# A change to a kernel

A Trainium2 kernel in raw Bass. Each change is traced through the code before it is run; then its result is given, and at the end why.

## The inputs

From the reference program:

~~~python
D_MODEL = 2048
BATCH = 1
SEQ = 256
DEPTH = 1
CHUNK = 64
HEAD_DIM = 128
SWA_Q_HEADS = 8
SWA_KV_HEADS = 2
WINDOW = 128
WINDOW_CHUNKS = WINDOW // CHUNK
SB_HEADS = 8
SB_BLOCK = 128
DN_HEADS = 8
DN_CONV = 4
SWA_Q_W = SWA_Q_HEADS * HEAD_DIM
SWA_KV_W = SWA_KV_HEADS * HEAD_DIM
SB_W = SB_HEADS * HEAD_DIM
DN_W = DN_HEADS * HEAD_DIM
IN_WIDTHS = (SWA_Q_W, SWA_KV_W, SWA_KV_W,
             SB_W, SB_W, SB_W,
             3 * DN_W, DN_HEADS, DN_HEADS, DN_W,
             D_MODEL, D_MODEL, D_MODEL)
N_IN = sum(IN_WIDTHS)
N_GROUPS = 4
EXPERTS_PER_GROUP = 8
N_EXPERTS = N_GROUPS * EXPERTS_PER_GROUP
TOP_K = 2
D_EXPERT = 512
MOE_BLOCK = 128
PLE_DIM = 256
kernel_name = "hybrid_swa_stickbreak_gdn_hiermoe"
~~~

The reference program's inputs, by name, type and shape:

~~~text
x: float32 [1, 256, 2048]
p: float32 [1, 1, 256, 256]
mix_norm: float32 [1, 2048]
w_in: float32 [1, 2048, 14864]
swa_q_norm: float32 [1, 128]
swa_k_norm: float32 [1, 128]
swa_sinks: float32 [1, 8]
sb_q_norm: float32 [1, 128]
sb_k_norm: float32 [1, 128]
dn_conv: float32 [1, 4, 3072]
dn_a_log: float32 [1, 8]
dn_dt_bias: float32 [1, 8]
dn_out_norm: float32 [1, 128]
w_branch_a: float32 [1, 1024, 2048]
w_branch_b: float32 [1, 1024, 2048]
w_branch_c: float32 [1, 1024, 2048]
w_out: float32 [1, 2048, 2048]
ffn_norm: float32 [1, 2048]
w_group: float32 [1, 2048, 4]
b_group: float32 [1, 4]
w_router: float32 [1, 2048, 32]
b_router: float32 [1, 32]
w_e_gate: float32 [1, 32, 2048, 512]
w_e_up: float32 [1, 32, 2048, 512]
w_e_down: float32 [1, 32, 512, 2048]
ple_norm: float32 [1, 2048]
w_ple_gate: float32 [1, 2048, 2048]
w_ple_proj: float32 [1, 256, 2048]
~~~

## The kernel

This version passes the check below. Parts that the changes do not touch are left out, as marked.

~~~python
import concourse.bass as bass
from concourse import mybir
from contextlib import ExitStack
F32 = mybir.dt.float32
F32R = mybir.dt.float32r
I32 = mybir.dt.int32
ALU = mybir.AluOpType
ACT = mybir.ActivationFunctionType
AX = mybir.AxisListType
ds = bass.ds
P = 128
D = 2048
KT = D // P
S = 256
TT = S // P
CH = 64
NCH = S // CH
NH = 8
# ... lines 19 to 21 left out
GATE = 8720
N_IN = GATE + 3 * D
NE, NG, EPG = 32, 4, 8
# ... lines 25 to 28 left out
HS = P ** -0.5
EPS = 1e-6
BIG = 1e30
F_NGC, F_BETA, F_BEG, F_KD, F_SINK, F_EGL, F_CONV = 0, 2, 4, 6, 8, 9, 13
NF = 25
# ... lines 34 to 39 stand in the diff
    ctx = ExitStack()
    with ctx:
        def sb(name, shape, dt=F32):
            return ctx.enter_context(nc.sbuf_tensor(name, shape, dt))
        sems = {}
        base = {name: (group, i) for group, names in (
            ("pool_step", ("iota", "ident", "consts")),
            ("pe_step", ("rows_bc", "abT", "ab_tok", "ksw_ss", "vT", "gc", "logits", "counts", "slots", "pT_mm")),
            ("act_step", ("x_rms", "abT_sb", "ksw_sq", "ksw_rt", "v_raw", "vt_sw", "ab_sp", "gc_exp", "egl", "x1_rms", "gexps",
                          "x3_rms")),
            ("dve_step", ("eps", "rb", "kT_sw", "ab_v", "g", "gc_sb", "maxes", "chosen", "windows", "jobs", "sel",
# ... lines 51 to 64 stand in the diff
                sems[name] = ctx.enter_context(nc.semaphore(name))
            return sems[name]
        def event(name, n):
            name, before = base.get(name, (name, 0))
            return sem(name), n + before
        ring_at = -(-nc.sbuf_base // 32) * 32
        ring = sb("ring", [P, 24576])
        x_tok_at = -(-nc.sbuf_base // 32) * 32
        x_tok = sb("x_tok", [P, TT, D])
        xnT_at = -(-nc.sbuf_base // 32) * 32
        xnT = sb("xnT", [P, KT, S])
        mo_at = -(-nc.sbuf_base // 32) * 32
# ... lines 77 to 83 stand in the diff
        nBb = hp[:, 2048:4096].rearrange("p (h s) -> p h s", h=NH)
        slot = [ring[:, 2048 * s:2048 * s + 2048].rearrange("p (t n) -> p t n", t=KT) for s in range(8)]
        arenas = [[ring, 16384, 24576], [mo, 0, 4096]]
        def tmp(n):
            for a in arenas:
# ... lines 89 to 94 left out
        za, sp, am, smx, pT = (tmp(384) for _ in range(5))
# ... lines 96 to 107 left out
        sm = sb("sm", [P, 16])
        head = sb("head", [P, NF, NH])
# ... lines 110 to 117 left out
        ident, ones, nones, negL, upper, capdn, nmask, cumc, sufc = (
            sb(n, [P, P]) for n in ("ident", "ones", "nones", "negL", "upper", "capdn", "nmask", "cumc", "sufc"))
# ... lines 120 to 133 left out
        tail = mo[:, KT * (NSLOT + WIN):10240]
# ... lines 135 to 138 left out
        ysb = raw_dn[:, :, :].rearrange("p a b -> p (a b)")[:, 0:512]
        pple = xnT[:, :, :].rearrange("p t s -> p (t s)").rearrange("p (t n) -> p t n", t=TT)
        h_tok = hp[:, :].rearrange("p (t k c) -> p t k c", t=TT, k=KT)
        x_n = hp[:, :].rearrange("p (t n) -> p t n", t=TT)
# ... lines 143 to 149 stand in the diff
        wl = [nc.alloc_sbuf_tensor_at(f"wl{p}", [P, KT, P], F32R, offset=ring_at + 8192 * p) for p in range(PAIRS)]
        h_hi = nc.alloc_sbuf_tensor_at("h_hi", [P, TT, KT, P], F32R, offset=xnT_at)
        h_lo = nc.alloc_sbuf_tensor_at("h_lo", [P, TT, KT, P], F32R, offset=hp_at)
        sel = nc.alloc_sbuf_tensor_at("sel", [P, TT, NSLOT], F32R, offset=mo_at + 4 * KT * (NSLOT + WIN))
        x3h = nc.alloc_sbuf_tensor_at("x3h", [P, KT, S], F32R, offset=mo_at + 4 * 4096)
        x3l = nc.alloc_sbuf_tensor_at("x3l", [P, KT, S], F32R, offset=hp_at)
# ... lines 156 to 169 stand in the diff
        bank = [ctx.enter_context(nc.psum_tensor(f"bank{i}", [P, 512], F32)) for i in range(8)]
        ab_psum = bank[6][:, 64:96].rearrange("p (t n) -> p t n", t=TT)
        w_in_v = w_in.rearrange("a (t p) n -> p (a t) n", p=P)
        w_br_v = [w.rearrange("a (t p) n -> p (a t) n", p=P) for w in (w_branch_a, w_branch_b, w_branch_c)]
        w_out_v = w_out.rearrange("a (t p) n -> p (a t) n", p=P)
# ... lines 175 to 185 left out
        def _(sp):
            sp.dma_start(x_tok[:], x.rearrange("a (t p) n -> p (a t) n", p=P)).then_inc(sem("x_in"), 16)
            sp.dma_start(ng[:], mix_norm.rearrange("a (t p) -> p (a t)", p=P)).then_inc(sem("ng_in"), 16)
            for s, c in enumerate((SWK, SWK + P)):
                sp.dma_start(slot[s], w_in_v[:, :, c:c + P]).then_inc(sem(f"full{s}"), 16)
            small = [(abw[:], w_in_v[:, :, DNAB:DNAB + 16]),
# ... lines 192 to 203 left out
            for i, (to, of) in enumerate(small):
                sp.dma_start(to, of).then_inc(sem("small_in"), 16)
            assert len(small) == SMALL
            for s, c in enumerate((SWV, SWV + P)):
                sp.dma_start(slot[2 + s], w_in_v[:, :, c:c + P]).then_inc(sem(f"full{2 + s}"), 16)
            for s in range(8):
                sp.wait_ge(*event("tile_mm", s + 1))
                sp.dma_start(slot[s % PAIRS], w_in_v[:, :, ds(tile_cols(s, 0), P)]).then_inc(sem(f"full{s % PAIRS}"), 16)
            with sp.Fori(1, NH) as h:
                for s in range(8):
# ... lines 214 to 249 stand in the diff
                sp.dma_start(pin[:, j, :], p.rearrange("l a (t p) n -> p (l a t) n", p=P)[:, j, :]).then_inc(sem("p_in"), 16)
            sp.dma_start(wpp[:], wpp_v).then_inc(sem("p_in"), 16)
            with sp.Fori(1, NE) as e:
                for i in range(6):
# ... lines 254 to 261 left out
            for j in range(NPL):
                for t in range(TT):
                    sp.wait_ge(*event("result", 2 * j + t + 1))
                    sp.dma_start(out_v[:, t, j * PN:j * PN + PN], x_tok[:, t, j * PN:j * PN + PN])\
# ... lines 266 to 268 left out
        def _(pool):
            sel_ = pool.affine_select
            pool.iota(ioi, pattern=[[1, NSLOT + WIN]], base=0, channel_multiplier=0)
            pool.memset(ident[:], 0.0)
# ... lines 273 to 277 left out
            pool.drain()
            pool.tensor_copy(iota[:], ioi).then_inc(sem("iota"), 1)
            sel_(out=ident[:], in_=ident[:], compare_op=ALU.not_equal, fill=1.0, base=0, pattern=[[-1, P]],
                 channel_multiplier=1).then_inc(sem("ident"), 1)
            sel_(out=negL[:], in_=nones[:], compare_op=ALU.is_ge, fill=0.0, base=0, pattern=[[-1, P]], channel_multiplier=1)
            sel_(out=upper[:], in_=ones[:], compare_op=ALU.is_gt, fill=0.0, base=0, pattern=[[1, P]], channel_multiplier=-1)
            for b in (0, 2):
                sel_(out=capsb[:, b, :], in_=capsb[:, b, :], compare_op=ALU.is_gt, fill=-BIG, base=0,
                     pattern=[[1, P]], channel_multiplier=-1)
            sel_(out=capdn[:], in_=capdn[:], compare_op=ALU.is_ge, fill=-BIG, base=0, pattern=[[1, P]], channel_multiplier=-1)
            sel_(out=nmask[:], in_=nones[:], compare_op=ALU.is_gt, fill=0.0, base=0, pattern=[[1, P]], channel_multiplier=-1)
            sel_(out=cumc[:], in_=ones[:], compare_op=ALU.is_ge, fill=0.0, base=0, pattern=[[1, P]], channel_multiplier=-1)
            sel_(out=sufc[:], in_=ones[:], compare_op=ALU.is_gt, fill=0.0, base=0, pattern=[[-1, P]], channel_multiplier=1)
            pool.drain()
# ... lines 292 to 294 left out
            pool.drain()
            pool.memset(sufc[CH:P, 0:CH], 0.0)
            pool.memset(masksw[CH:P, 1, CH:P], -BIG)
            pool.drain()
            pool.memset(masksw[0:CH, 0, CH:P], -BIG)
            pool.memset(masksw[0:CH, 2, CH:P], -BIG)
            pool.drain()
            pool.memset(masksw[:, 1, 0:CH], -BIG)
            pool.tensor_scalar(desc[:, 0:NG], iota[:, 0:NG], -1.0, float(NG), ALU.mult, ALU.add)
            pool.tensor_scalar(desc[:, NG:NG + NE], iota[:, 0:NE], -1.0, float(NE), ALU.mult, ALU.add)
            pool.tensor_scalar(thr[:], iota[0:NE, 0:8], float(WIN), float(WIN), ALU.mult, ALU.add)
            pool.drain().then_inc(sem("consts"), 1)
            def lo(p, t):
                pool.wait_ge(*event("w_hi", t + 1))
                pool.tensor_tensor(wl[p][:], slot[p], wh[p][:], ALU.subtract).then_inc(sem("w_lo"), 1)
            lo(0, 0)
            for i in range(8):
                t, k = i // 4, 4 * (i % 4)
                pool.wait_ge(*event("x_hi", i + 1))
                pool.tensor_tensor(xl[:, k:k + 4, t * P:t * P + P], xnT[:, k:k + 4, t * P:t * P + P],
                                   xh[:, k:k + 4, t * P:t * P + P], ALU.subtract).then_inc(sem("x_lo"), 1)
            lo(1, 1)
            pool.wait_ge(*event("small_in", 16 * SMALL))
            pool.tensor_copy(abh[:], abw)
            pool.drain()
            pool.tensor_tensor(abl[:], abw, abh[:], ALU.subtract).then_inc(sem("ab_parts"), 1)
            lo(2, 2)
            lo(3, 3)
            for s in range(8):
                lo(s % PAIRS, PRO + s)
# ... lines 325 to 336 stand in the diff
                    .then_inc(sem("h_lo"), 1)
            def ple_lo(j):
                pool.wait_ge(*event("p_hi", j + 1))
                pool.tensor_tensor(pll[j % 4][:], pl_slot[j % 4], plh[j % 2][:], ALU.subtract).then_inc(sem("p_lo"), 1)
            ple_lo(0)
            ple_lo(1)
            for i in range(8):
                t, k = i // 4, 4 * (i % 4)
                pool.wait_ge(*event("x3_hi", i + 1))
                pool.tensor_tensor(x3l[:, k:k + 4, t * P:t * P + P], x3T[:, k:k + 4, t * P:t * P + P],
                                   x3h[:, k:k + 4, t * P:t * P + P], ALU.subtract).then_inc(sem("x3_lo"), 1)
# ... lines 348 to 350 left out
        def _(pe):
            mm = pe.matmul
            pe.wait_ge(*event("ident", 1))
            def transposes(src, ready, evac, base):
                for i in range(8):
                    t, k = i // 4, 4 * (i % 4)
                    if i % 4 == 0:
                        pe.wait_ge(*event(ready, base // 4 + t + 1))
                    if i >= 4:
                        pe.wait_ge(*event(evac, base + i - 3))
                    for j in range(4):
                        m = pe.transpose(bank[2 + i % 4][:, j * P:j * P + P], src(t, k + j), ident[:])
                    m.then_inc(sem(evac + "_in"), 1)
            transposes(lambda t, k: x_n[:, t, k * P:k * P + P], "x_n", "xnT", 0)
            def tile(to, p, t, part=0, parts=1):
                steps = [(wh[p], x_, k) for k in range(KT) for x_ in (xh, xl)] + [(wl[p], xh, k) for k in range(KT)]
                n = len(steps) // parts
                if part == 0:
                    pe.wait_ge(*event("w_hi", t + 1))
                for i in range(part * n, part * n + n):
                    w_, x_, k = steps[i]
                    if i == 2 * KT:
                        pe.wait_ge(*event("w_lo", t + 1))
                    m = mm(to, w_[:, k, :], x_[:, k, :], start=(i == 0), stop=(i == len(steps) - 1))
                return m
            pe.wait_ge(*event("x_lo", 8))
            for g in range(2):
                tile(bank[0][:, g * S:g * S + S], g, g).then_inc(sem("tile_mm"), 1)
# ... lines 379 to 382 left out
            for i, (w_, x_) in enumerate(((abh, xh), (abh, xl), (abl, xh))):
# ... lines 384 to 391 left out
            for g in range(2):
                tile(bank[1][:, g * S:g * S + S], 2 + g, 2 + g).then_inc(sem("tile_mm"), 1)
# ... lines 394 to 408 left out
            def dense(h, q):
                s = q // 4
                if q % 4 == 0 and not (isinstance(h, int) and 8 * h + s < 2):
                    pe.wait_ge(*event("raw", 8 * h + s - 1))
                m = tile(bank[s % 2][:, 0:S], s % PAIRS, 8 * h + s + PRO, q % 4, 4)
                if q % 4 == 3:
                    m.then_inc(sem("tile_mm"), 1)
            def mix(m, n, dense):
# ... lines 417 to 505 left out
                for c in range(NCH):
                    t, r0 = c // 2, CH * (c % 2)
                    r = slice(r0, r0 + CH)
                    cc = slice(c * CH, c * CH + CH)
# ... lines 510 to 530 left out
                pe.wait_ge(*event("dn_osq", n))
                mm(bank[2][:, 0:S], ones[:], sq_dn[:, 0:S], start=True, stop=True).then_inc(sem("dn_oss"), 1)
            pe.wait_ge(*event("kT_sw", 1))
            pe.wait_ge(*event("v_raw", 1))
            for q in range(32):
# ... lines 536 to 578 stand in the diff
                for k in range(KT):
                    m = mm(bank[6][:, t * 36:t * 36 + 36], xnT[:, k, t * P:t * P + P], wr[:, k, :],
                           start=(k == 0), stop=(k == KT - 1))
            m.then_inc(sem("logits"), 1)
            pe.wait_ge(*event("chosen", 1))
# ... lines 584 to 595 left out
            mm(bank[2][:, 64:96], nwb, ident[0:NE, 0:NE], start=True, stop=True).then_inc(sem("slots"), 1)
# ... lines 597 to 612 left out
            def window(v, full, last):
                pe.wait_ge(*event("xw", v))
                pe.wait_ge(*event("hidden", v))
                for i, b in ((0, 0), (1, 0), (2, 1), (3, 1)):
                    pe.wait_ge(*event(f"mfull{i}", full))
                    for k in range(8):
                        for j in range(4):
# ... lines 620 to 622 left out
                            if last and i == 2 and k == 0 and j == 0:
# ... lines 624 to 637 left out
                pe.transpose(bank[2][:, S:S + P], hh, ident[:]).then_inc(sem("hT_mm"), 1)
                pe.wait_ge(*event("hidT", v))
                for i in range(2):
                    pe.wait_ge(*event(f"mfull{4 + i}", full))
# ... lines 642 to 650 left out
            def expert(e, e1):
                more = pe.value_load(jobs[0:1, 0, ds(e, 1)], min_val=0, max_val=7)
# ... lines 653 to 660 left out
            more = pe.value_load(jobs[0:1, 0, NE - 1:NE], min_val=0, max_val=7)
            w0 = pe.value_load(jobs[0:1, 1, NE - 1:NE], min_val=0, max_val=64)
            for t in range(TT):
                combine(w0 + more + 2, t).then_inc(sem("c_mm"), 1)
# ... lines 665 to 680 left out
            for i in range(NPL * TT):
                j, t = i // TT, i % TT
                b, rows_ = bank[4 + (i + 2) % 4][:, 0:PN], slice(t * P, t * P + P)
                if t == 0:
                    pe.wait_ge(*event("p_hi", j + 1))
# ... lines 686 to 691 left out
                if t == 0:
                    pe.wait_ge(*event("p_lo", j + 1))
# ... lines 694 to 703 left out
        def _(act):
            def f(out, in_, func, **kw):
                return act.activation(out, in_, func, **kw)
            def load_exp_ln():
                act.add_instruction(mybir.InstLoadActFuncSet(act_func_set_id=EXP_LN_SET, name=nc.get_next_instruction_name(),
                                                             engine=mybir.EngineType.Activation))
            def inverse_root(to, of, scale):
                f(to, of, ACT.Ln, scale=scale, bias=epsb[:, 0:1])
                act.drain()
                return f(to, to, ACT.Exp, scale=-0.5)
            load_exp_ln()
            def mean_squares(ready):
                for t in range(TT):
                    f(dump, x_tok[:, t, :], ACT.Square, accum_out=rs2[:, t:t + 1])
                    act.drain()
                inverse_root(rs2[:, 4:6], rs2[:, 0:2], 1.0 / D).then_inc(sem(ready), 1)
            act.wait_ge(*event("x_in", 16))
            act.wait_ge(*event("eps", 1))
            mean_squares("x_rms")
            def hi(h, s):
                p, before = s % PAIRS, 0 if isinstance(h, int) and h < 0 else 1 + 2 * h + s // PAIRS
                act.wait_ge(*event(f"full{p}", 16 * (before + 1)))
                f(wh[p][:], slot[p], ACT.Copy).then_inc(sem("w_hi"), 1)
            hi(-1, 0)
            hi(-1, 1)
            for i in range(8):
                t, k = i // 4, 4 * (i % 4)
                act.wait_ge(*event("xnT", i + 1))
                f(xh[:, k:k + 4, t * P:t * P + P], xnT[:, k:k + 4, t * P:t * P + P], ACT.Copy).then_inc(sem("x_hi"), 1)
# ... lines 733 to 735 left out
            f(abT[0:16, :], bank[7][0:16, 0:S], ACT.Copy).then_inc(sem("abT_sb"), 1)
            act.wait_ge(*event("tile_mm", 2))
            f(sq_sb, bank[0][:], ACT.Square).then_inc(sem("ksw_sq"), 1)
# ... lines 739 to 742 left out
            act.wait_ge(*event("tile_mm", 4))
            f(sq_dn, bank[1][:], ACT.Copy).then_inc(sem("v_raw"), 1)
            act.wait_ge(*event("vT", 1))
            f(vt_sw, bank[3][:].rearrange("p (g n) -> p g n", g=2), ACT.Copy).then_inc(sem("vt_sw"), 1)
# ... lines 747 to 750 left out
            act.drain()
            f(gt[:, 1, :], gt[:, 1, :], ACT.Exp, scale=-1.0)
            act.drain()
# ... lines 754 to 758 left out
            for i in range(0, 8, 2):
# ... lines 760 to 762 left out
                act.drain().then_inc(sem("Gb"), 1)
            f(head[:, F_EGL:F_EGL + 4, :], Gb.rearrange("p h (c s) -> p c h s", c=NCH)[:, :, :, CH - 1], ACT.Exp)\
                .then_inc(sem("egl"), 1)
            def evacuate(s, h):
                to = (raw_dn[:, 0, 3:], raw_dn[:, 1, 3:], raw_dn[:, 2, 3:], raw_v, raw_sb[:, 0, :], raw_sb[:, 1, :],
                      raw_z, raw_sw)[s]
                act.wait_ge(*event("tile_mm", 8 * h + s + PRO + 1))
                f(to, bank[s % 2][:, 0:S], ACT.Copy).then_inc(sem("raw"), 1)
            def mix(n, evac, hi, sigmoid_conv):
                act.drain()
                f(sq_sb, raw_sb[:, :, :].rearrange("p a s -> p (a s)"), ACT.Square).then_inc(sem("sb_sq"), 1)
                act.wait_ge(*event("dn_silu", n))
                f(sq_dn, cv[:, 0:2 * S], ACT.Square).then_inc(sem("dn_sq"), 1)
                f(sq_sw, raw_sw, ACT.Square).then_inc(sem("sw_sq"), 1)
# ... lines 777 to 780 left out
                act.wait_ge(*event("head", n))
# ... lines 782 to 787 left out
                f(v_sb, bank[5][:, 0:S].rearrange("p (t n) -> p t n", t=TT), ACT.Copy).then_inc(sem("sb_v"), 1)
# ... lines 789 to 792 left out
                act.drain()
                f(za, za, ACT.Exp, scale=-1.0)
                act.drain()
# ... lines 796 to 798 left out
                f(eG, Gb[:, ds(n - 1, 1), :].rearrange("p a s -> p (a s)"), ACT.Exp).then_inc(sem("dn_eg"), 1)
# ... lines 800 to 810 left out
                f(smx[:, P:3 * P], smx[:, P:3 * P], ACT.Exp, bias=sm[:, 3:4], accum_out=sm[:, 5:6])
                f(sm[:, 6:8], sm[:, 2:4], ACT.Exp, bias=hs[:, F_SINK:F_SINK + 1]).then_inc(sem("sw_exp"), 1)
# ... lines 813 to 816 left out
                f(pm, bank[7][:, 0:S], ACT.Copy).then_inc(sem("dn_roundp"), 1)
                act.wait_ge(*event("sw_prT", n))
                f(pT, bank[4][:, 0:384], ACT.Copy).then_inc(sem("sw_pT"), 1)
                hi(5)
                for r in range(5):
                    act.wait_ge(*event("dn_sqr", 6 * n - 5 + r))
                    f(pm, bank[7][:, 0:S], ACT.Copy).then_inc(sem("dn_roundp"), 1)
                    if r == 0:
                        act.wait_ge(*event("sw_av", n))
                        f(outs[:, 0, ds(n - 1, 1), :].rearrange("p a s -> p (a s)"), bank[5][:, 0:S], ACT.Copy)\
                            .then_inc(sem("sw_out"), 1)
                    if r == 3:
                        hi(6)
                    if r == 4:
                        f(ez, raw_z, ACT.Sigmoid).then_inc(sem("z_sig"), 1)
                        sigmoid_conv()
                    if r == 2:
                        evac(3)
                        act.wait_ge(*event("sb_av", n))
                        f(outs[:, 1, ds(n - 1, 1), :].rearrange("p a s -> p (a s)"), bank[5][:, S:2 * S], ACT.Copy)\
                            .then_inc(sem("sb_out"), 1)
                act.wait_ge(*event("dn_w", n))
                f(nwT, bank[7][:, 0:S], ACT.Copy, scale=-1.0).then_inc(sem("dn_nw"), 1)
                evac(4)
                hi(7)
                evac(5)
                hi(8)
# ... lines 844 to 846 left out
                f(sq_dn[:, 0:S], bank[4][:, 0:S], ACT.Square).then_inc(sem("dn_osq"), 1)
                hi(9)
# ... lines 849 to 851 left out
            def conv_sig(n):
                act.wait_ge(*event("dn_conv", n))
                f(ex, cv, ACT.Sigmoid).then_inc(sem("dn_sig"), 1)
            for s in range(8):
                hi(0, s + 2)
                evacuate(s, 0)
                if s == 5:
# ... lines 859 to 887 stand in the diff
            inverse_root(rs2[:, 4:6], rs2[:, 0:2], 1.0 / D).then_inc(sem("x1_rms"), 1)
            act.wait_ge(*event("logits", 1))
            for t in range(TT):
                f(h_hi[:, t, :, :], h_tok[:, t, :, :], ACT.Copy).then_inc(sem("h_hi"), 1)
            act.wait_ge(*event("maxes", 1))
            f(rsm[:, 8, :], rsm[:, 7, :], ACT.Exp)
            for t in range(TT):
                f(lg[:, t, 0:NG], lg[:, t, 0:NG], ACT.Exp, bias=rsm[:, 6, t:t + 1], accum_out=rsm[:, 9, t:t + 1])
            act.drain().then_inc(sem("gexps"), 1)
            for k in range(1, KT, 2):
                act.wait_ge(*event("gather_mm", k + 1))
                act.wait_ge(*event("gathered", k))
                f(xs[:, k, 0:NSLOT], bank[2 + k % 4][:], ACT.Copy, scale=ngf[:, k:k + 1]).then_inc(sem("gathered"), 1)
            def window(v):
                act.wait_ge(*event("gate_mm", v))
                f(eg, bank[0][:, 0:P], ACT.Sigmoid).then_inc(sem("gate_sig"), 1)
                act.wait_ge(*event("swT_mm", v))
                f(swT, bank[2][:, 0:S].rearrange("p (t n) -> p t n", t=TT), ACT.Copy).then_inc(sem("swT"), 1)
                act.wait_ge(*event("hT_mm", v))
                f(hT, bank[2][:, S:S + P], ACT.Copy).then_inc(sem("hidT"), 1)
                act.wait_ge(*event("y_mm", v))
                f(ysb, bank[3][:], ACT.Copy).then_inc(sem("y"), 1)
            act.wait_ge(*event("jobs", 1))
            with act.Fori(0, NE) as e:
                more = act.value_load(jobs[0:1, 0, ds(e, 1)], min_val=0, max_val=7)
                w0 = act.value_load(jobs[0:1, 1, ds(e, 1)], min_val=0, max_val=64)
                with act.Fori(0, more + 1) as w:
                    window(w0 + w + 1)
                act.drain().then_inc(sem("mused5"), 1)
            def ple_hi(j):
                act.wait_ge(*event(f"plfull{j % 4}", 16 * (j // 4 + 1)))
                f(plh[j % 2][:], pl_slot[j % 4], ACT.Copy).then_inc(sem("p_hi"), 1)
            ple_hi(0)
            ple_hi(1)
            load_exp_ln()
            act.wait_ge(*event("x2_all", 1))
            mean_squares("x3_rms")
            for i in range(8):
                t, k = i // 4, 4 * (i % 4)
                act.wait_ge(*event("x3T", i + 1))
                f(x3h[:, k:k + 4, t * P:t * P + P], x3T[:, k:k + 4, t * P:t * P + P], ACT.Copy).then_inc(sem("x3_hi"), 1)
            for i in range(NPL * TT):
# ... lines 930 to 933 left out
                f(pe_e[i % 2], bank[4 + (i + 2) % 4][:, 0:PN], ACT.Sigmoid).then_inc(sem("ple_sig"), 1)
# ... lines 935 to 937 left out
        def _(dve):
            tt, ts, stt = dve.tensor_tensor, dve.tensor_scalar, dve.scalar_tensor_tensor
            def nxt():
                dve.drain()
# ... lines 942 to 951 left out
            for t in range(TT):
                ts(x_n[:, t, :], x_tok[:, t, :], rs2[:, 4 + t:5 + t], None, ALU.mult).then_inc(sem("x_n"), 1)
# ... lines 954 to 971 left out
            tt(g_(0), ab_psum[:, :, 0:8], bc(rb[:, 0:8].unsqueeze(1), [P, TT, 8]), ALU.add).then_inc(sem("ab_v"), 1)
# ... lines 973 to 994 left out
            for i in range(8):
# ... lines 996 to 998 left out
                if i >= 1:
                    j = i - 1
                    if j % 2 == 0:
                        dve.wait_ge(*event("Gb", j // 2 + 1))
                        dve.engine_nop().then_inc(sem("diag_bc"), 1)
# ... lines 1004 to 1010 left out
            dve.drain().then_inc(sem("head"), 1)
            def tap(j, n):
                if j == 0:
                    dve.wait_ge(*event("raw", 8 * n - 5))
# ... lines 1015 to 1027 left out
            def mix(n, next_tap, next_silu):
                one = ds(n - 1, 1)
                dve.drain()
# ... lines 1031 to 1058 left out
                ts(sm[:, 2:4], sm[:, 0:2], hs[:, F_SINK:F_SINK + 1], -1.0, ALU.max, ALU.mult).then_inc(sem("sw_max"), 1)
# ... lines 1060 to 1067 left out
                dve.tensor_copy(p4[:, :, 1, :], bc(ident[:].unsqueeze(1), [P, TT, P])).then_inc(sem("dn_round"), 1)
                dve.wait_ge(*event("dn_eg", n))
                tt(eG, eG, qk_dn[:, 0:S], ALU.mult).then_inc(sem("decays_used"), 1)
# ... lines 1071 to 1073 left out
                tt(sm[:, 8:10], sm[:, 4:6], sm[:, 6:8], ALU.add)
                nxt()
                dve.reciprocal(sm[:, 10:12], sm[:, 8:10])
                nxt()
                ts(smx[:, 0:P], smx[:, 0:P], sm[:, 10:11], None, ALU.mult)
                ts(smx[:, P:3 * P], smx[:, P:3 * P], sm[:, 11:12], None, ALU.mult).then_inc(sem("sw_pr"), 1)
                for r in range(6):
# ... lines 1081 to 1084 left out
                    i = tt(p4[:, :, 1, :], b6[:, :, 1, :], p4[:, :, 1, :], ALU.add)
# ... lines 1086 to 1091 left out
                for c in range(NCH):
                    t, r = c // 2, slice(CH * (c % 2), CH * (c % 2) + CH)
                    dve.wait_ge(*event("dn_v", 4 * n - 3 + c))
                    dve.tensor_copy(vn[r, t * P:t * P + P], bank[6][r, t * P:t * P + P]).then_inc(sem("dn_vn"), 1)
                    if c < NCH - 1:
# ... lines 1097 to 1099 left out
                        else:
                            i = stt(state, state, hs[:, F_EGL + c:F_EGL + c + 1], bank[7][:, S:S + P], ALU.mult, ALU.add)
# ... lines 1102 to 1105 left out
                stt(outs[:, 2, one, :].rearrange("p a s -> p (a s)"), bank[4][:, 0:S], gains[:, 4:5], r_dn[:, 0:S],
                    ALU.mult, ALU.mult).then_inc(sem("head"), 1)
            for j in range(4):
                tap(j, 1)
            silu(1)
# ... lines 1111 to 1137 stand in the diff
                   ALU.mult).then_inc(sem("h_tok"), 1)
            evac_T(xnT, "hT", ngf)
            dve.wait_ge(*event("logits", 1))
            R = lambda i: rsm[:, i, :]
            b8 = lambda i, w: bc(rsm[:, i, :].unsqueeze(2), [P, TT, w])
            lp = bank[6][:, 0:72].rearrange("p (t n) -> p t n", t=TT)
            tt(lg[:], lp, bc(rb[:, 24:60].unsqueeze(1), [P, TT, 36]), ALU.add)
# ... lines 1145 to 1158 left out
            ts(gm, g4, 1.0, BIG, ALU.subtract, ALU.mult)
# ... lines 1160 to 1165 left out
            for t in range(TT):
                e4 = el[:, t, :].rearrange("p (g e) -> p g e", g=NG)
                tt(e4, e4, bc(gm[:, t, :].unsqueeze(2), [P, NG, EPG]), ALU.add)
            nxt()
            def first_max(m, first, one_hot, scratch):
# ... lines 1171 to 1176 left out
                dve.tensor_reduce(R(first), scratch, AX.X, ALU.max)
                nxt()
                tt(one_hot, bc(desc[:, NG:].unsqueeze(1), [P, TT, NE]), b8(first, NE), ALU.is_equal)
# ... lines 1180 to 1182 left out
            stt(el, oh1, -3e38, el, ALU.mult, ALU.add)
            nxt()
            first_max(4, 5, oh2, rt[:, 5])
            tt(R(7), R(4), R(2), ALU.subtract).then_inc(sem("maxes"), 1)
            O = rt[:, 6]
            tt(O, oh1, oh2, ALU.add).then_inc(sem("chosen"), 1)
# ... lines 1189 to 1195 left out
            ts(nwb, bc(thr[:, 0:1], [NE, P]), 1.0, None, ALU.add).then_inc(sem("windows"), 1)
# ... lines 1197 to 1214 left out
            ts(jobs[0:1, 0, :], bank[2][0:1, 64:96], 1.0, None, ALU.subtract).then_inc(sem("jobs"), 1)
# ... lines 1216 to 1240 left out
            dve.drain().then_inc(sem("y"), 1)
            dve.engine_nop().then_inc(sem("hidden"), 1)
            dve.engine_nop().then_inc(sem("x2"), 1)
            def add(v, t):
# ... lines 1245 to 1249 left out
            def window(v, c):
                dve.tensor_copy(xw, xs[:, :, ds(c, WIN)]).then_inc(sem("xw"), 1)
# ... lines 1252 to 1262 left out
            with dve.Fori(0, NE) as e:
                more = dve.value_load(jobs[0:1, 0, ds(e, 1)], min_val=0, max_val=7)
# ... lines 1265 to 1272 left out
            more = dve.value_load(jobs[0:1, 0, NE - 1:NE], min_val=0, max_val=7)
# ... lines 1274 to 1276 left out
            dve.drain().then_inc(sem("x2_all"), 1)
# ... lines 1278 to 1286 left out
            for t in range(TT):
                ts(x3n[:, t, :], x_tok[:, t, :], rs2[:, 4 + t:5 + t], None, ALU.mult).then_inc(sem("x3n"), 1)
# ... lines 1289 to 1291 left out
            for i in range(NPL * TT):
# ... lines 1293 to 1297 left out
                tt(x_tok[:, t, c], x_tok[:, t, c], pe_e[i % 2], ALU.add).then_inc(sem("result"), 1)
# ... lines 1299 to 1316 left out
~~~

## The check

Each version is built for the chip and then run in the instruction-level simulator with its race detector on. The run must end, and the outputs must be finite and agree with the reference within bounds. A version can fail by a data race, a semaphore race, a deadlock, NaN or inf, wrong values, a read of memory that it has not written, or a refusal by the build. The simulator fills memory that was never written with NaN and refuses most reads of bytes that still belong to an earlier tile.

## Change 1, to the kernel above

~~~diff
--- before.py
+++ after.py
@@ -34,6 +34,14 @@
 SMALL = 19
 EXP_LN_SET = 6
 PAIRS, PRO = 4, 4
+NG_U, NU, POOL_UNITS = 72, 88, 8
+def gate_units(i):
+    return range(4) if i == 0 else range(6 * i - 2, 6 * i + 2)
+def branch_units(i):
+    return range(6 * i + 8, 6 * i + 10) if i < 11 else range(70, 72)
+def out_units(n):
+    return range(NG_U + 4 * n, NG_U + 4 * n + 4)
+TRANSPOSE_AT = (26, 44, 62, 73)
 def hybrid_trunk(nc, x, p, mix_norm, w_in, swa_q_norm, swa_k_norm, swa_sinks, sb_q_norm, sb_k_norm, dn_conv,
                  dn_a_log, dn_dt_bias, dn_out_norm, w_branch_a, w_branch_b, w_branch_c, w_out, ffn_norm, w_group,
                  b_group, w_router, b_router, w_e_gate, w_e_up, w_e_down, ple_norm, w_ple_gate, w_ple_proj, out):
@@ -51,14 +59,13 @@
                           "x2_all", "pT"))) for i, name in enumerate(names)}
         base.update(h_tok=("x_n", 2), x3n=("x_n", 4), hT=("xnT", 8), hT_in=("xnT_in", 8), x3T=("xnT", 16),
                     x3T_in=("xnT_in", 16))
-        for b in range(3):
-            base[f"gfull{b}"] = (f"full{b}", 16 * (1 + 2 * NH))
-        base["g_hi"], base["g_lo"] = ("w_hi", PRO + 8 * NH), ("w_lo", PRO + 8 * NH)
+        for b in range(PAIRS):
+            base[f"ufull{b}"] = (f"full{b}", 16 * (1 + 2 * NH))
+        base["u_hi"], base["u_lo_pool"] = ("w_hi", PRO + 8 * NH), ("w_lo", PRO + 8 * NH)
         for b in range(4):
             base[f"plfull{b}"] = (f"mfull{b}", 16 * NE)
         base["x3_hi"], base["x3_lo"] = ("x_hi", 8), ("x_lo", 8)
-        base["p_hi"], base["p_lo"] = ("w_hi", PRO + 8 * NH + 3 * KT), ("w_lo", PRO + 8 * NH + 3 * KT)
-        base["wofull2"], base["wofull3"] = ("full0", 16 * (1 + 2 * NH + KT)), ("wofull0", 16)
+        base["p_hi"], base["p_lo"] = ("w_hi", PRO + 8 * NH + NU), ("w_lo", PRO + 8 * NH + POOL_UNITS)
         def sem(name):
             name = base.get(name, (name, 0))[0]
             if name not in sems:
@@ -77,7 +84,6 @@
         mo = sb("mo", [P, 10240])
         hp_at = -(-nc.sbuf_base // 32) * 32
         hp = sb("hp", [P, 4096])
-        merged = mo[:, 0:4096].rearrange("p (f s) -> p f s", f=KT)
         outs = mo[:, 4096:10240].rearrange("p (b h s) -> p b h s", b=3, h=NH)
         xs = mo[:, 0:KT * (NSLOT + WIN)].rearrange("p (t s) -> p t s", t=KT)
         Gb = hp[:, 0:2048].rearrange("p (h s) -> p h s", h=NH)
@@ -143,7 +149,7 @@
         x3T = hp[:, :].rearrange("p (t s) -> p t s", t=KT)
         x3n = mo[:, 0:4096].rearrange("p (t n) -> p t n", t=TT)
         dump = mo[:, 4096:6144]
-        br_slot = [hp[:, 1024 * b:1024 * b + 1024].rearrange("p (t n) -> p t n", t=8) for b in range(3)]
+        unit_slot = [ring[:, 2048 * i:2048 * i + 2048].rearrange("p (t n) -> p t n", t=4) for i in range(PAIRS)]
         xh = nc.alloc_sbuf_tensor_at("xh", [P, KT, S], F32R, offset=x_tok_at)
         xl = nc.alloc_sbuf_tensor_at("xl", [P, KT, S], F32R, offset=xnT_at)
         wh = [nc.alloc_sbuf_tensor_at(f"wh{p}", [P, KT, P], F32R, offset=ring_at + 8192 * (PAIRS + p)) for p in range(PAIRS)]
@@ -156,14 +162,18 @@
         plh = [nc.alloc_sbuf_tensor_at(f"plh{i}", [P, KT, 256], F32R, offset=ring_at + 16384 * (4 + i)) for i in range(2)]
         pll = [nc.alloc_sbuf_tensor_at(f"pll{i}", [P, KT, 256], F32R, offset=ring_at + 16384 * i) for i in range(4)]
         abh, abl = (nc.alloc_sbuf_tensor_at(n, [P, KT, 16], F32R, offset=mo_at + 4 * o) for n, o in (("abh", 8192), ("abl", 8448)))
-        wo_slot = [ring[:, c:c + 8192].rearrange("p (t n) -> p t n", t=KT) for c in (16384, 8192, 0, 16384)]
+        uh, ul = ([w[:].rearrange("p t n -> p (t n)").rearrange("p (k n) -> p k n", k=4) for w in ws] for ws in (wh, wl))
+        oh = nc.alloc_sbuf_tensor_at("oh", [P, 3, NH, S], F32R, offset=ring_at + 4 * 16384)
+        ol = nc.alloc_sbuf_tensor_at("ol", [P, 3, NH, S], F32R, offset=mo_at + 4 * 4096)
+        mh = nc.alloc_sbuf_tensor_at("mh", [P, KT, S], F32R, offset=mo_at)
+        ml = nc.alloc_sbuf_tensor_at("ml", [P, KT, S], F32R, offset=hp_at)
+        esig = [ring[:, 22528 + 512 * t:23040 + 512 * t] for t in range(TT)]
+        macc = [ring[:, 23552 + 512 * t:24064 + 512 * t] for t in range(TT)]
         m_flat = [ring[:, 4096 * i:4096 * i + 4096].rearrange("p (a n) -> p a n", a=1) for i in range(6)]
         m_gu = [ring[:, 4096 * i:4096 * i + 4096].rearrange("p (t n) -> p t n", t=8) for i in range(4)]
         m_down = [ring[:, 4096 * i:4096 * i + 4096].rearrange("p (a t n) -> p a t n", a=1, t=2) for i in (4, 5)]
         PN, NPL = 256, D // 256
         pl_slot = [ring[:, 4096 * i:4096 * i + 4096].rearrange("p (t n) -> p t n", t=KT) for i in range(4)]
-        esig = [ring[:, 14336 + 256 * b:14592 + 256 * b] for b in range(3)]
-        macc = ring[:, 15104:15360]
         pe_e = [mo[:, 8192 + 256 * i:8448 + 256 * i] for i in range(2)]
         wpp = hp[:, :].rearrange("p (t n) -> p t n", t=2)
         pin = raw_sb
@@ -214,36 +224,40 @@
                     sp.wait_ge(*event("tile_mm", 8 * h + s + 1))
                     sp.dma_start(slot[s % PAIRS], w_in_v[:, :, ds(tile_cols(s, 1) + (h - 1) * P, P)])\
                         .then_inc(sem(f"full{s % PAIRS}"), 16)
-            for b in range(3):
-                sp.wait_ge(*event("tile_mm", 8 * NH + b + 1))
-                sp.dma_start(slot[b], w_in_v[:, :, GATE + b * D:GATE + b * D + P]).then_inc(sem(f"gfull{b}"), 16)
-            sp.wait_ge(*event("decays_used", NH))
-            for b in range(3):
-                sp.dma_start(br_slot[b], w_br_v[b][:, :, 0:P]).then_inc(sem(f"bfull{b}"), 16)
-            sp.wait_ge(*event("head", NH + 1))
-            sp.dma_start(wo_slot[0], w_out_v[:, :, 0:512]).then_inc(sem("wofull0"), 16)
-            with sp.Fori(1, KT) as f:
-                for b in range(3):
-                    sp.wait_ge(*event(f"gused{b}", f))
-                    sp.dma_start(slot[b], w_in_v[:, :, ds(GATE + b * D + f * P, P)]).then_inc(sem(f"gfull{b}"), 16)
-                    sp.wait_ge(*event(f"bused{b}", f))
-                    sp.dma_start(br_slot[b], w_br_v[b][:, :, ds(P + (f - 1) * P, P)]).then_inc(sem(f"bfull{b}"), 16)
+            def unit_load(u):
+                if u < PAIRS:
+                    sp.wait_ge(*event("tile_mm", 8 * NH + u + 1))
+                else:
+                    sp.wait_ge(*event("unit_mm", u - PAIRS + 1))
+                if u >= NG_U:
+                    n, k = (u - NG_U) // 4, 4 * ((u - NG_U) % 4)
+                    of = w_out_v[:, k:k + 4, 512 * n:512 * n + 512]
+                else:
+                    for i in range(12):
+                        n, b = i // 3, i % 3
+                        if u in gate_units(i):
+                            k = 4 * (u - gate_units(i)[0])
+                            of = w_in_v[:, k:k + 4, GATE + b * D + 512 * n:GATE + b * D + 512 * n + 512]
+                        if u in branch_units(i):
+                            k = 4 * (u - branch_units(i)[0])
+                            of = w_br_v[b][:, k:k + 4, 512 * n:512 * n + 512]
+                sp.dma_start(unit_slot[u % PAIRS], of).then_inc(sem(f"ufull{u % PAIRS}"), 16)
+            for u in range(NU):
+                unit_load(u)
+                if u == 74:
+                    sp.wait_ge(*event("unit_mm", gate_units(11)[3] + 1))
+                    sp.dma_start(x_tok[:], x.rearrange("a (t p) n -> p (a t) n", p=P)).then_inc(sem("x_in"), 16)
             def expert_piece(i, e):
                 if i < 2:
                     return sp.dma_start(m_flat[i], weg_v[:, ds(e, 1), i * 4096:i * 4096 + 4096])
                 if i < 4:
                     return sp.dma_start(m_flat[i], weu_v[:, ds(e, 1), (i - 2) * 4096:(i - 2) * 4096 + 4096])
                 return sp.dma_start(m_down[i - 4], wed_v[:, ds(e, 1), 2 * (i - 4):2 * (i - 4) + 2, :])
-            for b in range(3):
-                sp.wait_ge(*event(f"gused{b}", KT))
-            sp.wait_ge(*event("merged", KT))
-            sp.dma_start(wo_slot[1], w_out_v[:, :, 512:1024]).then_inc(sem("wofull1"), 16)
-            sp.dma_start(x_tok[:], x.rearrange("a (t p) n -> p (a t) n", p=P)).then_inc(sem("x_in"), 16)
-            sp.dma_start(wo_slot[2], w_out_v[:, :, 1024:1536]).then_inc(sem("wofull2"), 16)
-            sp.wait_ge(*event("wo_mm", 2))
-            sp.dma_start(wo_slot[3], w_out_v[:, :, 1536:2048]).then_inc(sem("wofull3"), 16)
-            for i in (2, 3, 0, 1, 4, 5):
-                sp.wait_ge(*event("wo_mm", (6, 4, 8)[i // 2]))
+            for i in (4, 5, 0, 2, 1, 3):
+                if i == 4:
+                    sp.wait_ge(*event("mT_lo", 8))
+                elif i < 4:
+                    sp.wait_ge(*event("unit_mm", NU - 2 + 2 * (i % 2)))
                 expert_piece(i, 0).then_inc(sem(f"mfull{i}"), 16)
             sp.wait_ge(*event("gathered", KT))
             for j in range(TT):
@@ -325,12 +339,10 @@
             with pool.Fori(1, NH) as h:
                 for s in range(8):
                     lo(s % PAIRS, 8 * h + s + PRO)
-            def gates_lo(f):
-                for b in range(3):
-                    lo(b, 3 * f + b + PRO + 8 * NH)
-            gates_lo(0)
-            with pool.Fori(1, KT) as f:
-                gates_lo(f)
+            for u in range(POOL_UNITS):
+                pool.wait_ge(*event("u_hi", u + 1))
+                pool.tensor_tensor(ul[u % PAIRS], unit_slot[u % PAIRS], uh[u % PAIRS], ALU.subtract)\
+                    .then_inc(sem("u_lo_pool"), 1)
             for t in range(TT):
                 pool.wait_ge(*event("h_hi", t + 1))
                 pool.tensor_tensor(h_lo[:, t, :, :], h_tok[:, t, :, :], h_hi[:, t, :, :], ALU.subtract)\
@@ -536,43 +548,72 @@
                 dense(0, q)
             with pe.Fori(1, NH) as h:
                 mix(h - 1, h, lambda q: dense(h, q))
+            def unit(u, to, hi, lo, k0, first, last, part=0, parts=1):
+                p = u % PAIRS
+                steps = [(x_, w_, t, k) for x_, w_ in ((hi, uh), (lo, uh), (hi, ul)) for t in range(TT) for k in range(4)]
+                n = len(steps) // parts
+                if part == 0:
+                    pe.wait_ge(*event("u_hi", u + 1))
+                for j in range(part * n, part * n + n):
+                    x_, w_, t, k = steps[j]
+                    if j == 16 and u < POOL_UNITS:
+                        pe.wait_ge(*event("u_lo_pool", u + 1))
+                    elif j == 16:
+                        pe.wait_ge(*event("u_lo", u - POOL_UNITS + 1))
+                    m = mm(to[t][:], x_(k0 + k, t), w_[p][:, k, :], start=(first and j < 8 and k == 0),
+                           stop=(last and j >= 16 and k == 3))
+                if part == parts - 1:
+                    m.then_inc(sem("unit_mm"), 1)
+            tok = lambda t: slice(t * P, t * P + P)
+            def gate_unit(i, j, part=0, parts=1):
+                unit(gate_units(i)[j], bank[2 * (i % 2):2 * (i % 2) + 2], lambda k, t: xh[:, k, tok(t)],
+                     lambda k, t: xl[:, k, tok(t)], 4 * j, j == 0, j == 3, part, parts)
             def first_gates(q):
-                if 12 <= q < 28 and q % 2 == 0:
-                    b, part = (q - 12) // 8, (q - 12) // 2 % 4
-                    if part == 0:
-                        pe.wait_ge(*event("raw", 8 * NH + b - 1))
-                    m = tile(bank[b][:, 0:S], b, PRO + 8 * NH + b, part, 4)
-                    if part == 3:
-                        m.then_inc(sem(f"gused{b}"), 1)
+                if q == 0:
+                    pe.wait_ge(*event("raw", 8 * NH))
+                gate_unit(0, q // 8, q % 8, 8)
             mix(NH - 1, NH, first_gates)
             pe.wait_ge(*event("head", NH + 1))
-            def gates(f, first):
-                for b in range(3):
-                    if not first:
-                        pe.wait_ge(*event(f"gsig{b}", f))
-                    if not first or b == 2:
-                        tile(bank[b][:, 0:S], b, 3 * f + b + PRO + 8 * NH).then_inc(sem(f"gused{b}"), 1)
-                    pe.wait_ge(*event(f"bfull{b}", (f + 1) * 16))
-                    if not first:
-                        pe.wait_ge(*event("merged", f))
-                    for k in range(8):
-                        m = mm(bank[3 + b][:, 0:S], br_slot[b][:, k, :], outs[:, b, k, :], start=(k == 0), stop=(k == 7))
-                    m.then_inc(sem(f"bused{b}"), 1)
-            gates(0, True)
-            with pe.Fori(1, KT) as f:
-                gates(f, False)
-            pe.wait_ge(*event("merged", KT))
+            def gate(i):
+                if i >= 2:
+                    pe.wait_ge(*event("gsig", 2 * i - 2))
+                for j in range(4):
+                    gate_unit(i, j)
+            def branch(i):
+                b = i % 3
+                if i >= 1:
+                    pe.wait_ge(*event("prod", 2 * i))
+                if i < 3:
+                    pe.wait_ge(*event("o_hi", b + 1))
+                    pe.wait_ge(*event("o_lo", b + 1))
+                for j in range(2):
+                    unit(branch_units(i)[j], bank[4:6], lambda k, t: oh[:, b, k, tok(t)],
+                         lambda k, t: ol[:, b, k, tok(t)], 4 * j, j == 0, j == 1)
+            def merged_transposes(n):
+                for t in range(TT):
+                    pe.wait_ge(*event("merging", 6 * n + 5 + t))
+                    if n:
+                        pe.wait_ge(*event("mT_lo", 2 * n - 1 + t))
+                    for j in range(4):
+                        m = pe.transpose(bank[6 + t][:, j * P:j * P + P], macc[t][:, j * P:j * P + P], ident[:])
+                    m.then_inc(sem("mT_in"), 1)
+            for i in range(12):
+                if i < 11:
+                    gate(i + 1)
+                if i in (3, 6, 9):
+                    merged_transposes(i // 3 - 1)
+                branch(i)
             for n in range(4):
-                for t in range(TT):
-                    i = 2 * n + t
-                    if t == 0:
-                        pe.wait_ge(*event(f"wofull{n}", 16))
-                    if i >= 2:
-                        pe.wait_ge(*event("x1", i - 1))
-                    for k in range(KT):
-                        m = mm(bank[6 + t][:], merged[:, k, t * P:t * P + P], wo_slot[n][:, k, :],
-                               start=(k == 0), stop=(k == KT - 1))
-                    m.then_inc(sem("wo_mm"), 1)
+                pe.wait_ge(*event("gsig", 22 + 2 * n if n < 2 else 24))
+                if n >= 2:
+                    pe.wait_ge(*event("x1", 2 * n - 2))
+                for j in range(4):
+                    if n == 0:
+                        pe.wait_ge(*event("mT_lo", 2 * j + 2))
+                    unit(out_units(n)[j], bank[2 * (n % 2):2 * (n % 2) + 2], lambda k, t: mh[:, k, tok(t)],
+                         lambda k, t: ml[:, k, tok(t)], 4 * j, j == 0, j == 3)
+                    if n == 0 and j == 0:
+                        merged_transposes(3)
             transposes(lambda t, k: h_tok[:, t, k, :], "h_tok", "hT", 0)
             pe.wait_ge(*event("hT", 8))
             for t in range(TT):
@@ -859,29 +900,46 @@
                     conv_sig(1)
             with act.Fori(1, NH) as h:
                 mix(h, lambda s: evacuate(s, h), lambda s: hi(h, s), lambda: conv_sig(h + 1))
-            mix(NH, lambda s: None, lambda s: hi(NH, s) if s == 2 else None, lambda: None)
-            def gate_hi(b, t):
-                act.wait_ge(*event(f"gfull{b}", 16 * (t + 1)))
-                f(wh[b][:], slot[b], ACT.Copy).then_inc(sem("g_hi"), 1)
-            def gates(f1, more):
-                for b in range(3):
-                    act.wait_ge(*event(f"gused{b}", f1))
-                    f(esig[b], bank[b][:, 0:S], ACT.Sigmoid).then_inc(sem(f"gsig{b}"), 1)
-                    if more:
-                        gate_hi(b, f1)
-            gates(1, True)
-            with act.Fori(2, KT) as f1:
-                act.wait_ge(*event("merged", f1 - 1))
-                gates(f1, True)
-            act.wait_ge(*event("merged", KT - 1))
-            gates(KT, False)
-            load_exp_ln()
-            for i in range(8):
-                n, t = i // 2, i % 2
-                act.wait_ge(*event("x1", i + 1))
-                f(dump[:, n * 512:n * 512 + 512], x_tok[:, t, n * 512:n * 512 + 512], ACT.Square,
-                  accum_out=sm[:, 4 * t + n:4 * t + n + 1])
-                act.drain()
+            def unit_hi(u):
+                act.wait_ge(*event(f"ufull{u % PAIRS}", 16 * (u // PAIRS + 1)))
+                f(uh[u % PAIRS], unit_slot[u % PAIRS], ACT.Copy).then_inc(sem("u_hi"), 1)
+            def first_units(s):
+                if s in (2, 3, 5, 6, 7, 8):
+                    unit_hi(s if s < 4 else s - 1)
+            mix(NH, lambda s: None, first_units, lambda: None)
+            def sig(i):
+                act.wait_ge(*event("unit_mm", gate_units(i)[3] + 1))
+                if i:
+                    act.wait_ge(*event("merging", 2 * i))
+                for t in range(TT):
+                    f(esig[t], bank[2 * (i % 2) + t][:], ACT.Sigmoid).then_inc(sem("gsig"), 1)
+            def merged_hi(n):
+                for t in range(TT):
+                    act.wait_ge(*event("mT_in", 2 * n + t + 1))
+                    f(mh[:, 4 * n:4 * n + 4, t * P:t * P + P], bank[6 + t][:].rearrange("p (k n) -> p k n", k=4), ACT.Copy)\
+                        .then_inc(sem("mT_hi"), 1)
+            def x1_squares(n):
+                for t in range(TT):
+                    act.wait_ge(*event("x1", 2 * n + t + 1))
+                    f(dump[:, n * 512:n * 512 + 512], x_tok[:, t, n * 512:n * 512 + 512], ACT.Square,
+                      accum_out=sm[:, 4 * t + n:4 * t + n + 1])
+                    act.drain()
+            act.wait_ge(*event("head", NH + 1))
+            for b in range(3):
+                f(oh[:, b, :, :], outs[:, b, :, :], ACT.Copy).then_inc(sem("o_hi"), 1)
+            sig(0)
+            for u in range(8, NU):
+                if u % 6 == 1 and 13 <= u <= 73:
+                    sig((u - 7) // 6)
+                if u - 3 in TRANSPOSE_AT:
+                    merged_hi(TRANSPOSE_AT.index(u - 3))
+                if u == 80:
+                    load_exp_ln()
+                if u in (83, 87):
+                    x1_squares((u - 83) // 4)
+                unit_hi(u)
+            x1_squares(2)
+            x1_squares(3)
             for t in range(TT):
                 f(sm[:, 8 + 4 * t:12 + 4 * t], sm[:, 4 * t:4 * t + 4], ACT.Copy, accum_out=rs2[:, t:t + 1])
             act.drain()
@@ -1111,27 +1169,48 @@
             with dve.Fori(1, NH) as h:
                 mix(h, lambda j: tap(j, h + 1), lambda: silu(h + 1))
             mix(NH, lambda j: None, lambda: None)
-            def gates(f1, at_):
-                for b in range(3):
-                    dve.wait_ge(*event(f"gsig{b}", f1))
-                    dve.wait_ge(*event(f"bused{b}", f1))
-                    i = tt(esig[b], esig[b], bank[3 + b][:, 0:S], ALU.mult)
+            def unit_lo(u):
+                dve.wait_ge(*event("u_hi", u + 1))
+                tt(ul[u % PAIRS], unit_slot[u % PAIRS], uh[u % PAIRS], ALU.subtract).then_inc(sem("u_lo"), 1)
+            def prod(i):
+                b = i % 3
+                dve.wait_ge(*event("gsig", 2 * i + 2))
+                dve.wait_ge(*event("unit_mm", branch_units(i)[1] + 1))
+                if i >= 3 and b == 0:
+                    dve.wait_ge(*event("mT_in", 2 * (i // 3)))
+                for t in range(TT):
+                    tt(macc[t] if b == 0 else esig[t], esig[t], bank[4 + t][:], ALU.mult).then_inc(sem("prod"), 1)
+                nxt()
+                for t in range(TT):
                     if b:
-                        nxt()
-                        to = macc if b == 1 else merged[:, at_, :].rearrange("p a s -> p (a s)")
-                        i = tt(to, esig[b], esig[0] if b == 1 else macc, ALU.add)
-                i.then_inc(sem("merged"), 1)
-            dve.wait_ge(*event("head", NH + 1))
-            gates(1, ds(0, 1))
-            with dve.Fori(2, KT + 1) as f1:
-                gates(f1, ds(f1 - 1, 1))
-            for i in range(8):
-                n, t = i // 2, i % 2
-                dve.wait_ge(*event("wo_mm", i + 1))
-                o = x_tok[:, t, n * 512:n * 512 + 512]
-                if i == 0:
-                    dve.wait_ge(*event("x_in", 32))
-                tt(o, o, bank[6 + t][:], ALU.add).then_inc(sem("x1"), 1)
+                        tt(macc[t], macc[t], esig[t], ALU.add).then_inc(sem("merging"), 1)
+                    else:
+                        dve.engine_nop().then_inc(sem("merging"), 1)
+            def merged_lo(n):
+                for t in range(TT):
+                    dve.wait_ge(*event("mT_hi", 2 * n + t + 1))
+                    tt(ml[:, 4 * n:4 * n + 4, t * P:t * P + P], bank[6 + t][:].rearrange("p (k n) -> p k n", k=4),
+                       mh[:, 4 * n:4 * n + 4, t * P:t * P + P], ALU.subtract).then_inc(sem("mT_lo"), 1)
+            def x1_add(n):
+                dve.wait_ge(*event("unit_mm", out_units(n)[3] + 1))
+                dve.wait_ge(*event("x_in", 32))
+                for t in range(TT):
+                    o = x_tok[:, t, n * 512:n * 512 + 512]
+                    tt(o, o, bank[2 * (n % 2) + t][:], ALU.add).then_inc(sem("x1"), 1)
+            for b in range(3):
+                dve.wait_ge(*event("o_hi", b + 1))
+                tt(ol[:, b, :, :], outs[:, b, :, :], oh[:, b, :, :], ALU.subtract).then_inc(sem("o_lo"), 1)
+            for u in range(POOL_UNITS, NU):
+                if u % 6 == 1 and u >= 13 and (u - 13) // 6 < 11:
+                    prod((u - 13) // 6)
+                if u == 75:
+                    prod(11)
+                if u - 3 in TRANSPOSE_AT:
+                    merged_lo(TRANSPOSE_AT.index(u - 3))
+                if u in (79, 83, 87):
+                    x1_add((u - 79) // 4)
+                unit_lo(u)
+            x1_add(3)
             dve.wait_ge(*event("x1_rms", 1))
             for t in range(TT):
                 ts(h_tok[:, t, :, :], x_tok[:, t, :].rearrange("p (c k) -> p k c", k=KT), rs2[:, 4 + t:5 + t], None,
~~~

### Trace

1. Hunks in order.
- Constants: NG_U=72, NU=88, POOL_UNITS=8, and the unit maps.
- `base`: `ufull0..3`, `u_hi`, `u_lo_pool`; `p_hi`/`p_lo` are re-based.
- `merged`, `br_slot` and `wo_slot` go. `unit_slot`, `uh/ul`, `oh`, `ol`, `mh`, `ml`, and 512-wide `esig`/`macc` come.
- SP: one stream of 88 loads, the `x_tok` reload, first expert loads.
- Pool: units 0..7. PE: units, branches, transposes, out units on banks 0..7.
- ACT: `unit_hi`, `sig`, `merged_hi`, squares. DVE: `unit_lo`, `prod`, `merged_lo`, `x1_add`.

2. Unit map. Gates: i=0 gives 0..3, i=1 gives 4..7, i=2 gives 10..13, i=11 gives 64..67. Branches: 8,9; 14,15; ...; 68,69; 70,71. Every number below 72 occurs once, and PE's order gate(i+1), branch(i) walks them upwards. Column block n=i//3 and b=i%3 match in load and `prod`.

3. Bytes. `unit_slot[p]` is ring columns 2048p, the bytes of `wl[p]`; `uh` is 8192..16384. `oh` has 6144 columns, 16384..22528; `esig` ends at 23552 and `macc` at 24576, the ring's end. `ol` lies exactly on `outs`, `mh` on mo 0..4096, `ml` on hp 0..4096. The low parts overwrite their own source in place, element for element.

4. Old tenants of those bytes. Does `oh` hit live mix temporaries? ACT waits for `head` NH+1 first, the wait under which the old DMA filled ring 16384..24576. `ml` is first written at DVE u=29, after `o_hi` and thus after `head`; that replaces the removed `decays_used` wait.

5. Semaphore bases. Each `full` slot gets 1+16=17 loads before the units, so base 272 is right. `w_hi` is 68 after the last tile. In ACT's mix with h=7, hi(7,8) and hi(7,9) wait for full0/full1 at 16*18, which are the loads of units 0 and 1. `first_units` then maps s=2,3,5,6,7,8 to units 2..7, and the loop starts at 8: 88 increments. Pool adds 8 to `w_lo`, and `p_lo` is based on 68+8.

6. Slot reuse. Load u≥4 waits for `unit_mm` u-3, so unit u-4 is done with `uh` and `ul`. Loads 0..3 wait for `tile_mm` 65..68, the tiles that last used the slots. ACT's write of `uh` follows `ufull`, hence the same completion.

7. Last mix: can ACT hang in `unit_hi`? PE runs unit j in q=8j..8j+7, three of 24 steps each. s=5 needs unit 0 (q=7), as tile 1 did. s=6 needs q=15, which `evac(3)` already demanded at r=2. s=7 needs q=23, which `evac(5)` demanded right after. s=8 needs unit 3, q=31. ACT's next printed product is `dn_osq`, and PE waits for it in the last lines of its mix, after the q calls. Lines 844-846 and 510-530 are left out, so the exact spot of q=31 is unseen; no printed line makes PE need ACT in between. Units 2 and 3 at q=16 and 24 are asked later than the old tiles at q=8 and 12.

8. q=0 waits for `raw` 64. The last evacuations belong to ACT's mix with h=7, since mix(NH) has an empty `evac`. Banks 0 and 1 are then free of dense data. Other users of their upper halves in left-out lines are not visible.

9. Matmul flags. `start` is set for j=0 and j=4 (t=0 and t=1, separate banks) of the first unit; `stop` at j=19 and 23 of the last. One 512-column fp32 output fills one 2 KiB bank. By the Trainium skill's PSUM page the start clears only its own bank, so the t=1 start leaves t=0 alone.

10. Gate banks. gate(i) waits for `gsig` 2i-2, exactly sig(i-2)'s two reads of that pair. gate(1) takes banks 2,3 after PE's `head` wait. branch(i) waits for `prod` 2i, so DVE has left banks 4,5.

11. Steady order, i=2. ACT reaches sig(2) at u=19: needs unit 13 and `merging` 4, from prod(1) at DVE u=19. prod(1) needs `gsig` 4 (sig(1), u=13) and units 14,15, whose parts are made before 19. Unit 14 needs `prod` 2, at u=13. ACT's hi(18) needs unit 14 done. No cycle; for other i the unit numbers shift by 6 and the `merging`, `gsig` and `prod` counts by 2.

12. Transposes. n=0: PE does them after unit 25, waiting for `merging` 5,6 from prod(2) at u=25. ACT takes them at u=29 after hi(28), which needs only unit 24. DVE follows `mT_hi`, so the two engines read a bank in turn. n=1 waits for `mT_lo` 1,2 before refilling banks 6,7. prod(3) overwrites `macc` only after `mT_in` 2. n=1 and n=2 (u=47, 65) repeat this.

13. End. ACT sig(11) at u=73 needs `merging` 22, from prod(10) at DVE u=73. Units 70,71 need `prod` 22. prod(11) at DVE u=75 needs `unit_mm` 72, and hi(75) also needs only unit 71. PE runs unit 72 with `mT_lo` 2, then transposes(3) on `merging` 23,24 and `mT_lo` 5,6. ACT and DVE handle these at u=76, and unit 75 waits for `mT_lo` 8. Their parts for 73..75 are already made, so nobody is stuck.

14. Output banks. n=0 waits for `gsig` 22 (sig(10), banks 0,1), n=1 for 24, n=2 for `x1` 2, n=3 for `x1` 4. x1_add(0) at u=79 needs unit 75; x1_add(2) at u=87 needs unit 83. ACT squares at u=83 and 87 need `x1` 2 and 4, made at DVE 79 and 83. These run through.

15. `x_tok` aliases `xh`. The reload waits for `unit_mm` 68, after the last gate unit, and DVE waits for `x_in` 32. `dump` covers part of `ol`, but its first write after `ol` is made needs `x1` 1, after unit 75, past all branches.

16. Same-engine hazards on DVE: `prod` then `nxt()` then the add, and the b=0 `engine_nop` follows the drain, so `merging` covers the reads of `esig`. ACT rewrites `esig` after `merging` 2i. The [P,1] statistics keep their drains.

17. Expert loads. Pieces 4,5 wait for `mT_lo` 8: branches done, `macc` transposed. Pieces 0,2 wait for 86 (units 84,85 in slots 0,1), pieces 1,3 for 88.

18. Values. With tokens as stationary columns the result is [token, 512]. The transpose puts feature 512n+128j+p at k=4n+j, matching `w_out_v` rows and x's layout. Dropping only the low-by-low product is what `tile` does too. DVE's subtraction takes one PSUM input; Pool touches SBUF only.

19. Weighing: no count or alias printed is off. The riskiest new wait is unit_hi(7) in the last mix, closed as far as visible by PE's `dn_osq` wait coming after the q steps. Next is `oh` over the temporaries, closed by `act.wait_ge(*event("head", NH + 1))`. The forecast is a pass, with a small remainder for a hang in unseen lines.

Verdict before the run: it passes the check (chance of passing: 85 in 100).

### Result

The version passed the check. It also gave the right result on a Trainium2 chip.

## Why change 1 passed

A near version read memory that it had not written, or went out of bounds:

~~~text
RuntimeError: Attempt to read data for sbuf tensor uh0_72 (id: 71) accessed memory that's potentially conflicting with
  - wh0_51 (line 155, 
~~~

From that version to this one (the hunks that bear on the fault; 4 others are left out):

~~~diff
--- before.py
+++ after.py
@@ -163,6 +163,5 @@
         pll = [nc.alloc_sbuf_tensor_at(f"pll{i}", [P, KT, 256], F32R, offset=ring_at + 16384 * i) for i in range(4)]
         abh, abl = (nc.alloc_sbuf_tensor_at(n, [P, KT, 16], F32R, offset=mo_at + 4 * o) for n, o in (("abh", 8192), ("abl", 8448)))
-        uh = [nc.alloc_sbuf_tensor_at(f"uh{i}", [P, 4, 512], F32R, offset=ring_at + 8192 * (PAIRS + i)) for i in range(PAIRS)]
-        ul = [nc.alloc_sbuf_tensor_at(f"ul{i}", [P, 4, 512], F32R, offset=ring_at + 8192 * i) for i in range(PAIRS)]
+        uh, ul = ([w[:].rearrange("p t n -> p (t n)").rearrange("p (k n) -> p k n", k=4) for w in ws] for ws in (wh, wl))
         oh = nc.alloc_sbuf_tensor_at("oh", [P, 3, NH, S], F32R, offset=ring_at + 4 * 16384)
         ol = nc.alloc_sbuf_tensor_at("ol", [P, 3, NH, S], F32R, offset=mo_at + 4 * 4096)
@@ -343,5 +342,5 @@
             for u in range(POOL_UNITS):
                 pool.wait_ge(*event("u_hi", u + 1))
-                pool.tensor_tensor(ul[u % PAIRS][:], unit_slot[u % PAIRS], uh[u % PAIRS][:], ALU.subtract)\
+                pool.tensor_tensor(ul[u % PAIRS], unit_slot[u % PAIRS], uh[u % PAIRS], ALU.subtract)\
                     .then_inc(sem("u_lo_pool"), 1)
             for t in range(TT):
@@ -904,5 +903,5 @@
             def unit_hi(u):
                 act.wait_ge(*event(f"ufull{u % PAIRS}", 16 * (u // PAIRS + 1)))
-                f(uh[u % PAIRS][:], unit_slot[u % PAIRS], ACT.Copy).then_inc(sem("u_hi"), 1)
+                f(uh[u % PAIRS], unit_slot[u % PAIRS], ACT.Copy).then_inc(sem("u_hi"), 1)
             def first_units(s):
                 if s in (2, 3, 5, 6, 7, 8):
@@ -1173,5 +1172,5 @@
             def unit_lo(u):
                 dve.wait_ge(*event("u_hi", u + 1))
-                tt(ul[u % PAIRS][:], unit_slot[u % PAIRS], uh[u % PAIRS][:], ALU.subtract).then_inc(sem("u_lo"), 1)
+                tt(ul[u % PAIRS], unit_slot[u % PAIRS], uh[u % PAIRS], ALU.subtract).then_inc(sem("u_lo"), 1)
             def prod(i):
                 b = i % 3
~~~

The easiest place to break is the hand-over of units 0 and 1. Their high parts are not made by `unit_hi`. `first_units` starts at unit 2, and the last trip of ACT's `Fori` makes units 0 and 1: `hi(7, 8)` and `hi(7, 9)` wait for 16·18 on `full0` and `full1`, then run `f(wh[p][:], slot[p], ACT.Copy)`. Those bytes are written under `wh0` and `wh1`. Pool and PE read them as `uh[0]` and `uh[1]`.

In the passing version `uh, ul = ([w[:].rearrange(...)...] for ws in (wh, wl))` makes these views of the same tensors, so writer and reader share one owner. The flat 2048 columns also agree: `slot` cut as 16×128 and `unit_slot` cut as 4×512 cover the same contiguous run.

The near version allocated `uh0` as a separate tensor at `ring_at + 8192 * (PAIRS + i)`. Its message says a read of `uh0_72` conflicts with `wh0_51`, and names no reading instruction. Likely it is the first use of unit 0's high part, by PE or by Pool's subtraction. The deciding rule comes from the message: the simulator refuses most reads of a tensor while its bytes still belong to another allocated tensor.

The trace in hindsight. The forecast was right. Step 5 came closest: it found that `hi(7,8)` and `hi(7,9)` serve units 0 and 1, but never asked under which tensor name they write, so the risk the near run exposes was left unclosed. Step 3 noted the addresses only.

Step 3 is false in "The low parts overwrite their own source in place": `ml` lies on `hp`, while its sources are `bank[6 + t]` and `mh` on `mo`; the words hold for `ul` and `ol`.

Steps 7 and 8 rested on left-out lines for the place of q=31 and other users of banks 0 and 1. The pass settles both for the run: no hang, no reported bank conflict.

To carry over. When a new tensor is laid over old bytes, find who writes each first-read block, including a loop's look-ahead on its last trip, and check that writer and reader use the same allocated tensor or views of it.
